# A change to a kernel

A Trainium2 kernel in raw Bass. Each change is traced through the code before it is run; then its result is given, and at the end why.

## The inputs

From the reference program:

~~~python
D_MODEL = 1024
BATCH = 1
SEQ = 1024
DEPTH = 1
DEC_BATCH = 8
DEC_SEQ = 8
PAST_LEN = 2048
PAGE_SIZE = 128
D_ATTN = D_MODEL // 2
D_CONV = D_MODEL - D_ATTN
HEAD_DIM = 64
N_HEADS = D_ATTN // HEAD_DIM
N_KV_HEADS = 2
KV_DIM = N_KV_HEADS * HEAD_DIM
WINDOW = 128
BLOCK = 128
CONV_WIDTH = 31
CONV_GROUPS = 8
MEM_LEN = 256
MEM_HEADS = 4
MEM_HEAD_DIM = D_MODEL // MEM_HEADS
N_GROUPS = 4
EXPERTS_PER_GROUP = 8
N_EXPERTS = N_GROUPS * EXPERTS_PER_GROUP
TOP_K = 2
D_EXPERT = D_MODEL // 4
D_IN = D_ATTN + 2 * KV_DIM + 2 * D_CONV
EPS = 1e-6
NEG_INF = -1e30
kernel_name = 'hymba_swa_conformer_hmoe_step'
~~~

The reference program's inputs, by name, type and shape:

~~~text
x_prompt: float32 [1, 1024, 1024]
x_sample: float32 [8, 8, 1024]
cache_swa_k: float32 [1, 8, 128, 2, 64]
cache_swa_v: float32 [1, 8, 128, 2, 64]
state_conv: float32 [1, 8, 30, 512]
cache_mem_k: float32 [1, 8, 256, 4, 256]
cache_mem_v: float32 [1, 8, 256, 4, 256]
mem_prompt: float32 [1, 256, 1024]
norm_mix_g: float32 [1, 1024]
w_in: float32 [1, 1024, 1792]
q_norm_g: float32 [1, 64]
k_norm_g: float32 [1, 64]
attn_sinks: float32 [1, 8]
conv_dw_w: float32 [1, 31, 512]
conv_dw_b: float32 [1, 512]
conv_ln_g: float32 [1, 512]
conv_ln_b: float32 [1, 512]
w_out: float32 [1, 1024, 1024]
norm_xa_g: float32 [1, 1024]
norm_mem_g: float32 [1, 1024]
w_mq: float32 [1, 1024, 1024]
w_mk: float32 [1, 1024, 1024]
w_mv: float32 [1, 1024, 1024]
mq_norm_g: float32 [1, 256]
mk_norm_g: float32 [1, 256]
w_mo: float32 [1, 1024, 1024]
norm_ffn_g: float32 [1, 1024]
w_router_group: float32 [1, 1024, 4]
b_router_group: float32 [1, 4]
w_router_expert: float32 [1, 1024, 32]
b_router_expert: float32 [1, 32]
w_exp_gate: float32 [1, 32, 1024, 256]
w_exp_up: float32 [1, 32, 1024, 256]
w_exp_down: float32 [1, 32, 256, 1024]
~~~

## The kernel

This version passes the check below. Parts that the changes do not touch are left out, as marked.

~~~python
import numpy as np
import concourse.bass as bass
from concourse import mybir
from contextlib import ExitStack
D = 1024
DC = D // 128
SEQ, DEC_B, DEC_T = 1024, 8, 8
NS = DEC_B * DEC_T
NTOK = SEQ + NS
HEADS, HD, KVH = 8, 64, 2
CONV, TAPS = 512, 31
CC = CONV // 128
# ... lines 13 to 17 left out
NT = 9
# ... lines 19 to 69 left out
def rows_of(s):
    return NS if s == 0 else 128
def build(nc, i, o):
# ... lines 73 to 78 left out
    with ctx:
# ... lines 80 to 85 left out
        G = sb("G", 12800)
        cst = sb("cst", 256)
        ident, meanw = cst[:, 0:128], cst[:, 128:256]
# ... lines 89 to 103 left out
        st = sb("st", 96)
# ... lines 105 to 122 left out
        XR = [view(G, 4096 + 1024 * r, D) for r in range(4)]
        Z = view(G, 8192, D)
        HT = view(G, 9216, DC, 128)
        QN = view(G, 10240, 512)
        QT = view(G, 10752, 4, 128)
        KT = [view(G, 11264 + 128 * r, 128) for r in range(3)]
        VV = [view(G, 11648 + 128 * r, 128) for r in range(3)]
        KN = view(G, 12032, 128)
# ... lines 131 to 133 left out
        PT = view(W, RMO + 2048, 2, HEADS, 128)
        PTS = view(W, RMO + 2048, 2, KVH, 4 * NS)
# ... lines 136 to 210 left out
        B = [ctx.enter_context(nc.psum_tensor(f"bank{k}", [128, 512], f32)) for k in range(8)]
# ... lines 212 to 225 left out
        M = {n: sem(n) for n in """c_in memg_in small_in bc_in win_in wout_in wmq_in wmo_in dist_in wr_in skv_in rconst_in
            moved_out vec_tdone vec_ready mhalf_ready mean_eps
            x_sq x_rs z_ready zt_done ht_ready
            mk_done mv_done mk_sq mk_ssq mk_rs mk_normed mkn_ready mv_ready mkt_done mktA_ready mktD_ready mem_out
            pq_done pub_done qn_ready kn_ready v_ready kvu_out
            ub_sig u_ready qT_done uT_done kT_done qT_ready uT_ready kT_ready
            skt_done skt_ready qp2_zero qp2_ready sst_done sst_ready
            sc_done s_ready nm_ready s_exp p_ready ptA_done ptD_done ptA_ready ptD_ready pvA_done pvD_done otA_ready ot2D_ready
# ... lines 234 to 239 left out
        AFTER, ALIAS = {}, {}
        for name, (first, count) in {
            "q2_sq": ("mk_sq", 4),
            "q2_ssq": ("qk_ssq", 2 + 2 * NT),
# ... lines 244 to 246 left out
            "q2T_ready": ("qT_ready", NT),
            "sc2_done": ("sc_done", 4 * NT),
            "s2_exp": ("s_exp", 9 * NT),
            "nm2_ready": ("nm_ready", NT),
# ... lines 251 to 258 stand in the diff
            "mo_done": ("wo_done", 2 * NT),
            "x2_ready": ("x1_ready", 2 * NT),
            "mq_done": ("pq_done", NT),
            "den_ready": ("vec_ready", 3),
            "ln_scaled": ("mktA_ready", 2),
            "qk_ssq": ("mk_ssq", 2),
# ... lines 265 to 301 left out
        x_in, x1_in, x1_out, x2_out = ring("x_in", 4), ring("x1_in", 4), ring("x1_out", 4), ring("x2_out", 4)
# ... lines 303 to 307 left out
            g, j = n // PER_PASS - 1, 3 * (n % PER_PASS - 2)
            return [] if g < 0 or g >= PASSES - 1 or j < 0 else [2 * NT * g + j + c for c in range(3)]
        def bc(ap, n, axis):
# ... lines 311 to 316 stand in the diff
            if isinstance(e, int):
                g, up, dn = i["w_exp_gate"][0, e], i["w_exp_up"][0, e], i["w_exp_down"][0, e]
            else:
# ... lines 320 to 337 left out
        def _(sp):
# ... lines 339 to 342 left out
            sp.dma_start(XR[0], mem[0:128, :]).then_inc(x_in[0], 16)
# ... lines 344 to 346 left out
            sp.dma_start(XR[1], mem[128:256, :]).then_inc(x_in[1], 16)
# ... lines 348 to 361 left out
            for s in range(2):
                sp.dma_start(XR[s + 2][0:rows_of(s), :], x_rows(s)).then_inc(x_in[s + 2], 16)
# ... lines 364 to 386 left out
            for it in range(NT + 2):
                s1, s3 = it, it - 2
                if s3 >= 0:
                    sp.wait_ge(M["x1_ready"], 2 * s3 + 2)
                    k = (s3 + 2) % 4
                    sp.dma_start(tok_rows(x1_d, s3), XR[k][0:rows_of(s3), :]).then_inc(x1_out[k], 16)
                if 2 <= it + 2 < NT:
# ... lines 394 to 398 left out
                    sp.dma_start(XR[k], x_rows(it + 2)).then_inc(x_in[k], 16)
                if s1 == 0:
                    sp.wait_ge(M["kn_ready"], 1)
                    sp.wait_ge(M["v_ready"], 1)
                    sp.wait_ge(M["u_ready"], 1)
                    for b in range(DEC_B):
                        rows = slice(b * DEC_T, (b + 1) * DEC_T)
                        sp.dma_start(o["swa_k_s"][0, b, 128 - DEC_T:128].rearrange("t h d -> t (h d)"), KN[rows, :]).then_inc(M["kvu_out"], 16)
                        sp.dma_start(o["swa_v_s"][0, b, 128 - DEC_T:128].rearrange("t h d -> t (h d)"), VV[0][rows, :]).then_inc(M["kvu_out"], 16)
                        sp.dma_start(o["conv_s"][0, b, PAST - DEC_T:PAST], U[rows, :]).then_inc(M["kvu_out"], 16)
                if s1 == NT - 1:
                    sp.wait_ge(M["kn_ready"], NT)
                    sp.wait_ge(M["v_ready"], NT)
                    sp.wait_ge(M["u_ready"], NT)
                    sp.dma_start(o["swa_k_p"][0, 0].rearrange("t h d -> t (h d)"), KN).then_inc(M["kvu_out"], 16)
                    sp.dma_start(o["swa_v_p"][0, 0].rearrange("t h d -> t (h d)"), VV[(NT - 1) % 3]).then_inc(M["kvu_out"], 16)
# ... lines 415 to 419 left out
                if s1 == 3:
                    sp.wait_ge(M["pvA_done"], 1)
                    sp.wait_ge(M["pvD_done"], 1)
                    sp.wait_ge(M["s_ready"], 8)
                    load_rows(sp, w_mq, i["w_mq"][0], M["wmq_in"])
                if s3 == 6 or s3 == 7:
                    s = s3 - 6
                    sp.wait_ge(x1_out[s], 32)
                    sp.dma_start(XR[s][0:rows_of(s), :], tok_rows(x1_d, s)).then_inc(x1_in[s], 16)
# ... lines 429 to 435 left out
            for it in range(NT + 2):
# ... lines 437 to 445 left out
                if 2 <= it + 2 < NT:
# ... lines 447 to 449 left out
                    sp.dma_start(XR[k], tok_rows(x1_d, it + 2)).then_inc(x1_in[k], 16)
# ... lines 451 to 458 left out
                if 0 <= s2 < NT:
                    sp.wait_ge(M["x2_ready"], AFTER["x2_ready"] + 2 * s2 + 2)
                    if s2 <= 4:
                        sp.dma_start(tok_rows(x2_d, s2), XR[s2 % 4][0:rows_of(s2), :]).then_inc(x2_out[s2 % 4], 16)
# ... lines 463 to 504 left out
        def _(pool):
# ... lines 506 to 514 left out
            def norm_x(n, rows):
                pool.wait_ge(M["x_sq"], n + 1)
                rsqrt(st[0:rows, n % 2:n % 2 + 1], st[0:rows, 2 + n % 2:3 + n % 2], "x_rs", 1.0 / D)
            norm_x(0, 128)
            pool.wait_ge(M["mk_ssq"], 1)
            rsqrt(st[:, 4:8], st[:, 8:12], "mk_rs", 1.0 / MHD)
            norm_x(1, 128)
# ... lines 522 to 527 stand in the diff
                    n = rows_of(s3)
                    pool.wait_ge(M["lnr_ready"], s3 + 1)
                    rsqrt(st[0:n, 90:91], st[0:n, 91:92], "ln_rs", 1.0)
                if s1 < NT:
# ... lines 532 to 538 stand in the diff
            pool.wait_ge(M["wo_done"], 2 * NT)
            pool.memset(PTP, 0.0).then_inc(M["ptp_zero"], 1)
            for it in range(NT + 2):
                s1, s2, s3 = it, it - 1, it - 2
# ... lines 543 to 550 left out
                if s1 + 1 < NT:
                    norm_x(s1 + NT + 3, rows_of(s1 + 1))
# ... lines 553 to 596 left out
        def _(pe):
            pe.wait_ge(M["c_in"], 16)
            pe.wait_ge(M["memg_in"], 16)
            pe.transpose(B[6][:, 0:8], STAGE[0:8, :], ident[0:8, 0:8]).then_inc(M["vec_tdone"], 1)
            def turn_z(n, rows, banks=(1, 0)):
                pe.wait_ge(M["z_ready"], n + 1)
                if n >= 1:
                    pe.wait_ge(M["ht_ready"], 2 * n)
                for half in range(2):
# ... lines 606 to 608 left out
                    mm.then_inc(M["zt_done"], 1)
# ... lines 610 to 623 left out
            for m in range(2):
                turn_z(m, 128)
                pe.wait_ge(M["ht_ready"], 2 * m + 2)
# ... lines 627 to 635 left out
                if m == 0:
# ... lines 637 to 639 left out
                    for c in range(CC):
                        mm = pe.transpose(B[6][:, 64 + 32 * c:64 + 32 * c + TAPS], DWS[0:TAPS, c * 128:(c + 1) * 128], ident[0:TAPS, 0:TAPS])
# ... lines 642 to 657 left out
                for half in range(2):
                    for c in range(4):
                        k = 4 * half + c
                        mm = pe.transpose(B[6 + half][:, c * 128:(c + 1) * 128], MK_N[:, k // 2, (k % 2) * 128:(k % 2) * 128 + 128], ident)
                    mm.then_inc(M["mkt_done"], 1)
            pe.wait_ge(M["mktA_ready"], 2)
            pe.wait_ge(M["mktD_ready"], 2)
            for it in range(NT + 2):
                s1, s2, s3 = it, it - 1, it - 2
# ... lines 667 to 674 stand in the diff
                if 0 <= s2 < NT:
                    n2 = rows_of(s2)
                    pe.wait_ge(M["qn_ready"], s2 + 1)
                    if s2 == 0:
# ... lines 679 to 684 stand in the diff
                    pe.wait_ge(M["u_ready"], s2 + 1)
                    if s2 >= 2:
                        pe.wait_ge(M["ln_scaled"], AFTER["ln_scaled"] + s2 - 1)
# ... lines 688 to 698 stand in the diff
                            for kv in range(KVH):
                                part = slice(64 * kv, 64 * kv + 64)
                                lhs = QTS[part, b, :, :].rearrange("p j t -> p (j t)")
                                pe.matmul(B[2 + kv][rows, at:at + 128], lhs, SKT[part, b, :], start=True, stop=True)
                                mm = pe.matmul(B[2 + kv][rows, at + 128:at + 192], lhs, KT[0][part, 0:n2], start=True, stop=True)
                                if b == DEC_B - 1:
                                    mm.then_inc(M["sc_done"], 2)
                    else:
                        for j in range(4):
                            for kt in ([0] if s2 >= 2 else []) + [1]:
                                for kv in range(KVH):
                                    part = slice(64 * kv, 64 * kv + 64)
                                    at = 256 * (j % 2) + 128 * kt
                                    mm = pe.matmul(B[2 + 2 * kv + j // 2][:, at:at + 128], QT[part, j, :], KT[(s2 - 1 + kt) % 3][part, :], start=True, stop=True)
                                    if kt and j % 2 == 1:
                                        mm.then_inc(M["sc_done"], 1)
# ... lines 715 to 724 left out
                if s1 < NT:
                    pe.wait_ge(M["ht_ready"], 2 * (s1 + 3))
# ... lines 727 to 730 left out
                    project(B[2], 0, 512, w_in, n1).then_inc(M["pq_done"], 1)
                    if s2 >= 0:
                        pe.wait_ge(M["s_ready"], 8 * s2 + (6 if s2 else 8))
                    project(B[3], 512, 768, w_in, n1).then_inc(M["pkv_done"], 1)
                    if s3 >= 0:
                        ln_variance(s3)
                    project(B[4], 1280, 1792, w_in, n1).then_inc(M["pub_done"], 1)
# ... lines 738 to 741 left out
                    project(B[5], 768, 1280, w_in, n1).then_inc(M["pua_done"], 1)
# ... lines 743 to 756 left out
                if 0 <= s2 < NT:
                    pt = PTS if s2 == 0 else PT
                    kts = [1] if s2 == 1 else [0, 1]
                    seen = 0 if s2 == 0 else 2 * s2 - (1 if s2 >= 2 else 0)
                    pe.wait_ge(M["p_ready"], s2 + 1)
                    if s1 < NT:
                        pe.wait_ge(M["ht_ready"], 2 * (s1 + 3))
                    if s3 >= 1:
                        pe.wait_ge(M["x1_ready"], 2 * s3)
                    for k, kt in enumerate(kts):
                        keys = slice(kt * 128, kt * 128 + (n2 if s2 == 0 and kt else 128))
                        nk = keys.stop - keys.start
                        if k:
                            pe.wait_ge(M["ub_sig"], min(s1 + 1, NT))
                        for h in range(2 if s2 == 0 else 4):
                            src = SS[:, 0, h, keys] if s2 == 0 else S[:, h, keys]
                            mm = pe.transpose(B[4 * k][0:nk, h * 128:(h + 1) * 128], src, ident)
                        mm.then_inc(M["ptA_done"], 1)
                        for h in range(2 if s2 == 0 else 4):
                            src = SS[:, 1, h, keys] if s2 == 0 else S[:, 4 + h, keys]
                            mm = pe.transpose(B[6 if k else 1][0:nk, h * 128:(h + 1) * 128], src, ident)
                        mm.then_inc(M["ptD_done"], 1)
                if 0 <= s3:
                    if s3 == 0:
                        pe.wait_ge(M["wout_in"], 48)
# ... lines 782 to 789 stand in the diff
                        for c in range(8):
                            lhs = OT[:, c, 0:n3] if c < 4 else CT[:, c - 4, 0:n3]
# ... lines 792 to 799 stand in the diff
                            pe.matmul(B[6][part, 0:4 * NS], VV[0][0:n2, part], pt[0:n2, 1, kv, :], start=True, stop=False, skip_group_check=True)
                        for b in range(DEC_B):
                            cols = slice(32 * b, 32 * b + 32)
                            for part, kv in halves:
                                mm = pe.matmul(B[6][part, cols], SV[:, b, part], pt[:, 0, kv, cols], start=False, stop=(b == DEC_B - 1), skip_group_check=True)
                                if b == DEC_B - 1:
                                    mm.then_inc(M["pvD_done" if kv else "pvA_done"], 1)
                    else:
                        for k, kt in enumerate(kts):
                            for part, kv in halves:
                                mm = pe.matmul(B[6][part, :], VV[(s2 - 1 + kt) % 3][:, part], pt[:, kt, 4 * kv:4 * kv + 4, :], start=(k == 0), stop=(kt == 1), skip_group_check=True)
                                if kt == 1:
                                    mm.then_inc(M["pvD_done" if kv else "pvA_done"], 1)
            def turn_memory(b):
                pe.wait_ge(mk_in[b % 2], 16 * (b // 2 + 1))
                for mt in range(2):
                    for half, (got, done) in enumerate((("mkbA_ready", "mkb_tA"), ("mkbD_ready", "mkb_tD"))):
# ... lines 817 to 819 left out
                        for c in range(4):
                            k = 4 * half + c
                            mm = pe.transpose(bank[:, c * 128:(c + 1) * 128], MKB[b % 2][:, mt, k * 128:(k + 1) * 128], ident)
# ... lines 823 to 837 left out
            for it in range(NT + 3):
                s1, s2, s3, s4 = it, it - 1, it - 2, it - 3
                if s1 < NT:
                    n1 = rows_of(s1)
                    if s1 >= 2:
                        pe.wait_ge(M["pt2A_ready"], AFTER["pt2A_ready"] + s1 - 1)
                        pe.wait_ge(M["pt2D_ready"], AFTER["pt2D_ready"] + s1 - 1)
# ... lines 845 to 848 left out
                if 0 <= s2 < NT:
                    n2 = rows_of(s2)
# ... lines 851 to 861 left out
                    if s2 == 0:
                        pe.wait_ge(M["q2T_ready"], AFTER["q2T_ready"] + 2)
                        pe.wait_ge(M["qp2_ready"], DEC_B)
                        pe.wait_ge(M["ht_ready"], 2 * (s1 + NT + 3))
# ... lines 866 to 878 left out
                if s1 < NT:
                    pe.wait_ge(M["ht_ready"], 2 * (s1 + NT + 3))
# ... lines 881 to 885 left out
                    project(B[4], 0, 512, w_mq, n1).then_inc(M["mq_done"], 1)
# ... lines 887 to 893 left out
                if s1 < NT:
                    project(B[5], 512, 1024, w_mq, n1).then_inc(M["mq_done"], 1)
                if 0 <= s2 < NT:
# ... lines 897 to 910 left out
                    pe.wait_ge(M["pt2A_ready"], AFTER["pt2A_ready"] + s2 + 1)
                    pe.wait_ge(M["pt2D_ready"], AFTER["pt2D_ready"] + s2 + 1)
# ... lines 913 to 1047 left out
        def _(act):
            act.wait_ge(M["vec_tdone"], 1)
            act.activation(cvec[:, 0:8], B[6][:, 0:8], ACT.Copy).then_inc(M["vec_ready"], 1)
            def sum_sq(n, rows, src):
                act.activation(JUNK[0:rows, :], src[0:rows, :], ACT.Square, accum_out=st[0:rows, n % 2:n % 2 + 1]).then_inc(M["x_sq"], 1)
            act.wait_ge(x_in[0], 16)
            sum_sq(0, 128, XR[0])
            for m in range(2):
                for half in range(2):
                    act.wait_ge(M["mk_done"], 2 * m + half + 1)
                    if half == 0:
                        act.wait_ge(M["zt_done"], 2 * m + 2)
                    act.activation(Z[:, 512 * half:512 * half + 512], B[2 + half][:, :], ACT.Square).then_inc(M["mk_sq"], 1)
                if m == 0:
                    act.wait_ge(M["vec_tdone"], 2)
                    act.activation(cvec[:, 8:NV], B[6][:, 8:NV], ACT.Copy).then_inc(M["vec_ready"], 1)
                    act.activation(view(dwT, 0, CC, TAPS), B[6][:, 64:192].rearrange("p (c t) -> p c t", c=CC)[:, :, 0:TAPS], ACT.Copy).then_inc(M["vec_ready"], 1)
                act.wait_ge(x_in[m + 1], 16)
                act.wait_ge(M["x_sq"], m + 1)
                sum_sq(m + 1, 128 if m == 0 else rows_of(0), XR[m + 1])
                for half in range(2):
                    act.wait_ge(M["mv_done"], 2 * m + half + 1)
                    act.activation(MV[:, m, 512 * half:512 * half + 512], B[4 + half][:, :], ACT.Copy).then_inc(M["mv_ready"], 1)
                act.wait_ge(M["mkt_done"], 2 * m + 1)
                act.activation(MKT[:, 0:4, m * 128:(m + 1) * 128], B[6][:, :].rearrange("p (c t) -> p c t", c=4), ACT.Copy).then_inc(M["mktA_ready"], 1)
                act.wait_ge(M["mkn_ready"], m + 1)
# ... lines 1074 to 1083 stand in the diff
                    src = B[6][:, :].rearrange("p (j t) -> p j t", j=4)[:, :, 0:n2]
                    if s2 == 0:
                        act.activation(QTS.rearrange("p b j t -> p j b t"), src.rearrange("p j (b t) -> p j b t", t=DEC_T), ACT.Copy, scale=cvec[:, V_GQ:V_GQ + 1]).then_inc(M["qT_ready"], 1)
                    else:
                        act.activation(QT, src, ACT.Copy, scale=cvec[:, V_GQ:V_GQ + 1]).then_inc(M["qT_ready"], 1)
                    act.wait_ge(M["uT_done"], s2 + 1)
                    src = B[7][:, :].rearrange("p (c t) -> p c t", c=CC)
                    if s2 == 0:
                        act.activation(UTS[:, :, :, PAST:PAST + DEC_T], src[:, :, 0:n2].rearrange("p c (b t) -> p c b t", t=DEC_T), ACT.Copy).then_inc(M["uT_ready"], 1)
                    else:
                        act.wait_ge(M["conv_tap"], CC * TAPS * max(s2 - 1, 1))
                        act.wait_ge(M["halo"], s2)
                        act.activation(UT[s2 % 2][:, :, PAST:PAST + 128], src, ACT.Copy).then_inc(M["uT_ready"], 1)
                    act.wait_ge(M["nm_ready"], s2 + 1)
                    c0, c1 = key_range(s2)
                    for h in range(4 if s2 == 0 else HEADS):
                        sh = SS[:, h // 2, h % 2, :] if s2 == 0 else S[:, h, c0:c1]
                        act.activation(sh, sh, ACT.Exp, bias=st[:, 50 + h:51 + h], scale=SCALE,
                                       accum_out=st[:, 58 + h:59 + h]).then_inc(M["s_exp"], 2 if s2 == 0 else 1)
                    nh = 4 if s2 == 0 else HEADS
                    act.activation(st[:, 74:74 + nh], st[:, 66:66 + nh], ACT.Exp).then_inc(M["s_exp"], 1)
                if 0 <= s3:
                    n3 = rows_of(s3)
                    act.wait_ge(M["xc_ready"], s3 + 1)
                    act.activation(TMP[:, 0:CC * n3], Y[s3].rearrange("p c t -> p (c t)"), ACT.Square).then_inc(M["ln_sq"], 1)
# ... lines 1109 to 1122 left out
                if s1 < NT:
                    n1 = rows_of(s1)
# ... lines 1125 to 1129 left out
                    act.activation(U[0:n1, :], B[4][0:n1, :], ACT.Sigmoid).then_inc(M["ub_sig"], 1)
                    if s1 == 0:
                        for half in range(2):
                            act.wait_ge(M["skt_done"], half + 1)
                            act.activation(SKT[:, 4 * half:4 * half + 4, :], B[6 + half][:, :].rearrange("p (b t) -> p b t", b=4), ACT.Copy).then_inc(M["skt_ready"], 1)
                        act.wait_ge(M["mktA_ready"], 2)
                        act.wait_ge(M["mktD_ready"], 2)
                        for g in range(2):
                            act.wait_ge(M["sst_done"], g + 1)
                            for b in range(4):
                                a = act.activation(UTS[:, :, 4 * g + b, 0:PAST],
                                                   B[1 - g][:, :].rearrange("p (c t) -> p c t", c=CC)[:, :, PAST * b:PAST * b + PAST], ACT.Copy)
                            a.then_inc(M["sst_ready"], 1)
                if 0 <= s2 < NT:
                    pt = PTS if s2 == 0 else PT
                    kts = [1] if s2 == 1 else [0, 1]
                    seen = 0 if s2 == 0 else 2 * s2 - (1 if s2 >= 2 else 0)
                    for k, kt in enumerate(kts):
                        nk = n2 if s2 == 0 and kt else 128
                        act.wait_ge(M["ptA_done"], seen + k + 1)
                        if k == 0 and s2 >= 1:
                            act.wait_ge(M["pvD_done"], s2)
                        if s2 == 0:
# ... lines 1153 to 1158 stand in the diff
                    act.wait_ge(M["pkv_done"], AFTER["pkv_done"] + s1 + 1)
                    if s1 >= 1:
                        act.wait_ge(M["kT_done"], s1)
# ... lines 1162 to 1177 stand in the diff
                if 0 <= s2 < NT:
                    act.wait_ge(M["pvA_done"], s2 + 1)
                    act.wait_ge(M["pvD_done"], s2 + 1)
                    if s2 >= 1:
                        act.wait_ge(M["wo_done"], 2 * s2)
                        act.activation(OT, B[6][:, :].rearrange("p (j t) -> p j t", j=4), ACT.Copy).then_inc(M["otA_ready"], 1)
                    else:
                        act.activation(OT[:, :, 0:NS].rearrange("p j (b t) -> p b j t", t=DEC_T),
                                       B[6][:, 0:4 * NS].rearrange("p (b j t) -> p b j t", b=DEC_B, j=4), ACT.Copy).then_inc(M["otA_ready"], 1)
                if it == NT + 1:
                    act.wait_ge(x1_in[0], 16)
                    act.wait_ge(M["ptD_done"], 2 * NT - 1)
                    sum_sq(NT + 2, rows_of(0), XR[0])
            for it in range(NT + 2):
                s1, s2, s3 = it, it - 1, it - 2
                if 0 <= s3:
                    n3 = rows_of(s3)
                    act.wait_ge(M["x2_ready"], AFTER["x2_ready"] + 2 * s3 + 2)
                    act.activation(SQ2[0:n3, :], XR[s3 % 4][0:n3, :], ACT.Square, accum_out=st[0:n3, 40:41]).then_inc(M["z3_sq"], 1)
                if s2 == 0:
                    for b in range(DEC_B):
                        for mt in range(2):
# ... lines 1200 to 1202 left out
                            act.activation(MKTB[b % 2][:, 0:4, mt * 128:(mt + 1) * 128], B[4 if mt == 0 else 0][:, :].rearrange("p (c t) -> p c t", c=4), ACT.Copy).then_inc(M["mkbA_ready"], 1)
                if 0 <= s2 < NT:
                    n2 = rows_of(s2)
# ... lines 1206 to 1208 left out
                    if s2 == 0:
                        for g in range(2):
                            act.activation(S2S[:, g, :], B[2][:, 256 * g:256 * g + 256], ACT.Exp, bias=st[:, 50 + g:51 + g], scale=MSCALE,
                                           accum_out=st[:, 58 + g:59 + g]).then_inc(M["s2_exp"], 2)
                    for h in range(MH if s2 else 0):
                        act.activation(S2[0:n2, h, :], B[2 + h // 2][0:n2, 256 * (h % 2):256 * (h % 2) + 256], ACT.Exp, bias=st[0:n2, 50 + h:51 + h], scale=MSCALE,
                                       accum_out=st[0:n2, 58 + h:59 + h]).then_inc(M["s2_exp"], 1)
# ... lines 1216 to 1218 left out
                    if s2 == 0:
# ... lines 1220 to 1223 left out
                        a.then_inc(M["pt2A_ready"], 1)
                        act.wait_ge(M["oT_done"], 1)
                        dst, src = gather_ot(0)
                        act.activation(dst, src, ACT.Copy).then_inc(M["ot2A_ready"], 1)
                    else:
                        act.activation(PT2[:, 0, :, 0:n2], B[0][:, :].rearrange("p (h t) -> p h t", h=4)[:, :, 0:n2], ACT.Copy).then_inc(M["pt2A_ready"], 1)
                        act.wait_ge(M["pv2A_done"], AFTER["pv2A_done"] + s2)
                        act.wait_ge(M["mo_done"], AFTER["mo_done"] + 2 * s2)
                        act.activation(OT2[:, 0:4, 0:n2], B[6][:, :].rearrange("p (c t) -> p c t", c=4)[:, :, 0:n2], ACT.Copy).then_inc(M["ot2A_ready"], 1)
                if s1 < NT:
                    n1 = rows_of(s1)
                    act.wait_ge(M["zt_done"], 2 * (s1 + NT + 3))
                    for half in range(2):
                        act.wait_ge(M["mq_done"], AFTER["mq_done"] + 2 * s1 + half + 1)
                        act.activation(Z[0:n1, 512 * half:512 * half + 512], B[4 + half][0:n1, :], ACT.Square).then_inc(M["q2_sq"], 1)
                if s1 + 1 < NT:
                    nxt = s1 + 1
                    act.wait_ge(x1_in[nxt % 4], 16 * (nxt // 4 + 1))
                    if s3 >= 0:
                        act.wait_ge(M["z3_sq"], AFTER["z3_sq"] + s3 + 1)
                    act.wait_ge(M["x_sq"], nxt + NT + 2)
                    act.activation(SQ2[0:rows_of(nxt), :], XR[nxt % 4][0:rows_of(nxt), :], ACT.Square,
                                   accum_out=st[0:rows_of(nxt), (nxt + NT + 2) % 2:(nxt + NT + 2) % 2 + 1]).then_inc(M["x_sq"], 1)
# ... lines 1247 to 1249 left out
            def expert_step(n):
# ... lines 1251 to 1254 left out
                act.activation(AT[p], B[4 + p][:, 0:256].rearrange("p (c t) -> p c t", c=2), ACT.Copy).then_inc(M["at_ready"], 1)
# ... lines 1256 to 1258 left out
                act.activation(YB[p][:, 0:512], B[6][:, :], ACT.Copy).then_inc(M["yb_readyA"], 1)
# ... lines 1260 to 1262 left out
            with act.Fori(1, OVER) as n:
                with act.If(total > n):
# ... lines 1265 to 1267 left out
                    act.activation(AT[0], B[4][:, 0:256].rearrange("p (c t) -> p c t", c=2), ACT.Copy).then_inc(M["over_atr"], 1)
                    act.wait_ge(y_out[0], n * 16 + 8 * NE)
                    act.wait_ge(M["over_dn"], AFTER["over_dn"] + n * 2 - 1)
                    act.activation(YB[0][:, 0:512], B[6][:, :], ACT.Copy).then_inc(M["over_yA"], 1)
        @block.vector
        def _(dve):
# ... lines 1274 to 1280 left out
            def norm_z(n, rows, src):
                dve.wait_ge(M["x_rs"], n + 1)
                if n >= 1:
                    dve.wait_ge(M["zt_done"], 2 * n)
                dve.tensor_scalar(Z[0:rows, :], src[0:rows, :], st[0:rows, 2 + n % 2:3 + n % 2], None, ALU.mult).then_inc(M["z_ready"], 1)
            def take_hT(n, rows, v, banks=(1, 0)):
                for half in range(2):
                    dve.wait_ge(M["zt_done"], 2 * n + half + 1)
                    src = B[banks[half]][:, :].rearrange("p (c t) -> p c t", c=4)[:, :, 0:rows]
                    dve.tensor_tensor(HT[:, 4 * half:4 * half + 4, 0:rows], src, gain(v + 4 * half, 4, rows), ALU.mult).then_inc(M["ht_ready"], 1)
            link(dve.memset(LG[:, :], 0.0))
            dve.wait_ge(x_in[0], 16)
            norm_z(0, 128, XR[0])
            for m in range(2):
# ... lines 1295 to 1301 left out
                dve.tensor_reduce(st[:, 4:8], Z.rearrange("p (h d) -> p h d", h=MH), X, ALU.add).then_inc(M["mk_ssq"], 1)
# ... lines 1303 to 1340 left out
            for it in range(NT + 2):
                s1, s2, s3 = it, it - 1, it - 2
                if s1 < NT:
                    n1 = rows_of(s1)
                    if s1 >= 1:
                        dve.wait_ge(M["pua_done"], AFTER["pua_done"] + s1)
# ... lines 1347 to 1359 stand in the diff
                    if s2 == 0:
                        dve.wait_ge(M["skv_in"], 80)
                        link(dve.tensor_tensor(JSINK, sink_bc[:, :].rearrange("p (k j) -> p k j", k=KVH), bc(JROW, KVH, 1), ALU.mult))
# ... lines 1363 to 1368 left out
                    if s2 == 0:
                        for kv in range(KVH):
                            dve.wait_ge(M["sc_done"], 2 * kv + 2)
                            dve.tensor_tensor(SS[:, kv], B[2 + kv][:, :].rearrange("p (g k) -> p g k", g=2)[:, :, 0:192], DIST_S[:, kv], ALU.add).then_inc(M["s_ready"], 4)
                    else:
                        for k, h in enumerate((0, 1, 4, 5, 2, 3, 6, 7)):
                            if k % 2 == 0:
                                dve.wait_ge(M["sc_done"], 4 * s2 + k // 2 + 1)
# ... lines 1377 to 1395 left out
                if 0 <= s2 < NT:
# ... lines 1397 to 1403 left out
                    pt = PTS if s2 == 0 else PT
                    kts = [1] if s2 == 1 else [0, 1]
                    seen = 0 if s2 == 0 else 2 * s2 - (1 if s2 >= 2 else 0)
# ... lines 1407 to 1411 left out
                if 0 <= s3:
                    dve.wait_ge(M["ln_rs"], s3 + 1)
                    dve.tensor_scalar(LND[0:n3, 0:n3], ident[0:n3, 0:n3], st[0:n3, 91:92], float(CONV), ALU.mult, ALU.mult).then_inc(M["ln_diag"], 1)
# ... lines 1415 to 1421 left out
                if 0 <= s3:
                    tmp = TMP[:, 0:CC * n3]
                    dve.wait_ge(M["ln_sig"], s3 + 1)
                    if s3 >= 1:
                        dve.wait_ge(M["wo_done"], 2 * s3)
# ... lines 1427 to 1453 stand in the diff
                    if s1:
                        dve.wait_ge(M["qT_done"], s1)
                    for kv in range(2):
                        a = dve.tensor_tensor(qdst[:, kv], B[2][0:n1, 256 * kv:256 * kv + 256].rearrange("p (j d) -> p j d", j=4),
                                              bc(st[0:n1, 22 + 4 * kv:26 + 4 * kv], HD, 2), ALU.mult)
                    a.then_inc(M["qn_ready"], 1)
                    kdst = KN[0:n1, :].rearrange("p (h d) -> p h d", h=KVH)
                    link(dve.tensor_tensor(kdst, B[3][0:n1, 0:128].rearrange("p (h d) -> p h d", h=KVH), bc(st[0:n1, 30:32], HD, 2), ALU.mult))
                    dve.tensor_tensor(kdst, kdst, bc(gk_bc[0:n1, :], KVH, 1), ALU.mult).then_inc(M["kn_ready"], 1)
                if 0 <= s2 < NT:
                    conv_taps(s2, CUTS[4 if s1 < NT else 3], CUTS[5] if s2 else CC * TAPS)
                if 0 <= s3:
                    xr = XR[(s3 + 2) % 4]
# ... lines 1467 to 1532 left out
            for it in range(NT + 3):
                s1, s2, s3, s4 = it, it - 1, it - 2, it - 3
                if s1 < NT:
                    n1 = rows_of(s1)
                    dve.wait_ge(M["mq_done"], AFTER["mq_done"] + 2 * s1) if s1 else dve.wait_ge(M["pua_done"], AFTER["pua_done"] + NT)
                    take_hT(s1 + NT + 2, n1, V_XA)
                if 0 <= s2 < NT:
                    n2 = rows_of(s2)
# ... lines 1541 to 1559 left out
                if 0 <= s3 < NT:
# ... lines 1561 to 1565 left out
                    dve.tensor_scalar(Z3[0:n3, :], XR[s3 % 4][0:n3, :], st[0:n3, 41:42], None, ALU.mult).then_inc(M["z3_ready"], 1)
# ... lines 1567 to 1599 left out
                        dve.tensor_copy(PT2[:, 1, :, 0:n2], B[1][:, :].rearrange("p (h t) -> p h t", h=4)[:, :, 0:n2]).then_inc(M["pt2D_ready"], 1)
# ... lines 1601 to 1789 left out
~~~

## The check

Each version is built for the chip and then run in the instruction-level simulator with its race detector on. The run must end, and the outputs must be finite and agree with the reference within bounds. A version can fail by a data race, a semaphore race, a deadlock, NaN or inf, wrong values, a read of memory that it has not written, or a refusal by the build. The simulator fills memory that was never written with NaN and refuses most reads of bytes that still belong to an earlier tile.

## Change 1, to the kernel above

~~~diff
--- before.py
+++ after.py
@@ -251,8 +251,8 @@
             "p2_ready": ("p_ready", NT),
             "pt2A_done": ("ptA_done", 2 * NT - 1),
             "pt2D_done": ("ptD_done", 2 * NT - 1),
-            "pt2A_ready": ("ptA_ready", 2 * NT - 1),
-            "pt2D_ready": ("ptD_ready", 2 * NT - 1),
+            "pt2A_ready": ("ptA_ready", 3 * NT - 2),
+            "pt2D_ready": ("ptD_ready", NT),
             "pv2A_done": ("pvA_done", NT),
             "pv2D_done": ("pvD_done", NT),
             "ot2A_ready": ("otA_ready", NT),
@@ -311,6 +311,8 @@
             if axis == 2:
                 return ap[:, :, None].to_broadcast([ap.shape[0], ap.shape[1], n])
             return ap[:, None, :].to_broadcast([ap.shape[0], n, ap.shape[1]])
+        def copies_before(s):
+            return 3 * s - (2 if s >= 2 else 0)
         def key_range(s):
             return (0, 192) if s == 0 else (128, 256) if s == 1 else (0, 256)
         def load_expert(eng, e, u, landed):
@@ -522,6 +524,7 @@
             pool.wait_ge(M["mk_ssq"], 2)
             rsqrt(st[:, 4:8], st[:, 8:12], "mk_rs", 1.0 / MHD)
             norm_x(2, rows_of(0))
+            norm_x(3, rows_of(1))
             for it in range(NT + 2):
                 s1, s2, s3 = it, it - 1, it - 2
                 if s3 >= 0:
@@ -532,7 +535,7 @@
                     n = rows_of(s1)
                     pool.wait_ge(M["qk_ssq"], AFTER["qk_ssq"] + 2 * s1 + 2)
                     rsqrt(st[0:n, 12:22], st[0:n, 22:32], "qk_rs", 1.0 / HD)
-                if s1 + 1 < NT:
+                if 0 < s1 and s1 + 1 < NT:
                     norm_x(s1 + 3, rows_of(s1 + 1))
             norm_x(NT + 2, rows_of(0))
             pool.memset(QP2, 0.0).then_inc(M["qp2_zero"], 1)
@@ -667,8 +670,8 @@
                 if s1 < NT:
                     n1 = rows_of(s1)
                     if s1 >= 2:
-                        pe.wait_ge(M["ptA_ready"], 2 * (s1 - 1) - (1 if s1 >= 3 else 0))
-                        pe.wait_ge(M["ptD_ready"], 2 * (s1 - 1) - (1 if s1 >= 3 else 0))
+                        pe.wait_ge(M["ptA_ready"], copies_before(s1 - 1))
+                        pe.wait_ge(M["ptD_ready"], s1 - 1)
                     if s1:
                         pe.wait_ge(M["u_ready"], s1)
                     turn_z(s1 + 2, n1, (5, 4) if s1 else (1, 0))
@@ -679,6 +682,9 @@
                         pe.wait_ge(M["skt_ready"], 2)
                     else:
                         pe.wait_ge(M["otA_ready"], s2)
+                    pe.wait_ge(M["kn_ready"], s2 + 1)
+                    pe.wait_ge(M["v_ready"], s2 + 1)
+                    pe.transpose(B[3][:, 256:256 + n2], KN[0:n2, :], ident[0:n2, 0:n2]).then_inc(M["kT_done"], 1)
                     for j in range(4):
                         mm = pe.transpose(B[6][:, j * 128:j * 128 + n2], QN[0:n2, j * 128:(j + 1) * 128], ident[0:n2, 0:n2])
                     mm.then_inc(M["qT_done"], 1)
@@ -688,11 +694,10 @@
                     for c in range(CC):
                         mm = pe.transpose(B[7][:, c * 128:c * 128 + n2], U[0:n2, c * 128:(c + 1) * 128], ident[0:n2, 0:n2])
                     mm.then_inc(M["uT_done"], 1)
-                    pe.wait_ge(M["kn_ready"], s2 + 1)
-                    pe.wait_ge(M["v_ready"], s2 + 1)
-                    pe.transpose(B[3][:, 256:256 + n2], KN[0:n2, :], ident[0:n2, 0:n2]).then_inc(M["kT_done"], 1)
                     pe.wait_ge(M["qT_ready"], s2 + 1)
                     pe.wait_ge(M["kT_ready"], s2 + 1)
+                    if s1 < NT:
+                        pe.wait_ge(M["ht_ready"], 2 * (s1 + 3))
                     if s2 == 0:
                         for b in range(DEC_B):
                             rows, at = slice(32 * (b % 4), 32 * (b % 4) + 32), 256 * (b // 4)
@@ -782,8 +787,8 @@
                     pe.wait_ge(M["otA_ready"], s3 + 1)
                     pe.wait_ge(M["ct_ready"], s3 + 1)
                     if 0 <= s2 < NT:
-                        pe.wait_ge(M["ptA_ready"], seen + 1)
-                        pe.wait_ge(M["ptD_ready"], seen + 1)
+                        pe.wait_ge(M["ptA_ready"], copies_before(s2) + 1)
+                        pe.wait_ge(M["ptD_ready"], s2 + 1)
                     elif s3 >= 1:
                         pe.wait_ge(M["x1_ready"], 2 * s3)
                     for half in range(2):
@@ -792,8 +797,8 @@
                             mm = pe.matmul(B[half][0:n3, :], lhs, w_out[:, c, 512 * half:512 * half + 512], start=(c == 0), stop=(c == 7))
                         mm.then_inc(M["wo_done"], 1)
                 if 0 <= s2 < NT:
-                    pe.wait_ge(M["ptA_ready"], seen + len(kts))
-                    pe.wait_ge(M["ptD_ready"], seen + len(kts))
+                    pe.wait_ge(M["ptA_ready"], copies_before(s2 + 1))
+                    pe.wait_ge(M["ptD_ready"], s2 + 1)
                     halves = [(slice(64 * kv, 64 * kv + 64), kv) for kv in range(KVH)]
                     if s2 == 0:
                         for part, kv in halves:
@@ -1074,10 +1079,16 @@
                 act.dma_start(o["mem_k"][0, 0, m * 128:(m + 1) * 128].rearrange("t h d -> t (h d)"), MK_N.rearrange("p h d -> p (h d)")).then_inc(M["mem_out"], 16)
                 act.wait_ge(M["mv_ready"], 2 * m + 2)
                 act.dma_start(o["mem_v"][0, 0, m * 128:(m + 1) * 128].rearrange("t h d -> t (h d)"), MV[:, m, :]).then_inc(M["mem_out"], 16)
+            act.wait_ge(x_in[3], 16)
+            sum_sq(3, rows_of(1), XR[3])
             for it in range(NT + 2):
                 s1, s2, s3 = it, it - 1, it - 2
                 if 0 <= s2 < NT:
                     n2 = rows_of(s2)
+                    act.wait_ge(M["kT_done"], s2 + 1)
+                    if s2 >= 2:
+                        act.wait_ge(M["sc_done"], 4 * (s2 - 1))
+                    act.activation(KT[s2 % 3][:, 0:n2], B[3][:, 256:256 + n2], ACT.Copy).then_inc(M["kT_ready"], 1)
                     act.wait_ge(M["qT_done"], s2 + 1)
                     if s2 == 0:
                         act.wait_ge(M["vec_ready"], 3)
@@ -1153,6 +1164,12 @@
                             act.activation(pt[0:nk, kt, 0, :], B[4 * k][0:nk, 0:256], ACT.Copy).then_inc(M["ptA_ready"], 1)
                         else:
                             act.activation(pt[:, kt, 0:4, :], B[4 * k][:, :].rearrange("p (h t) -> p h t", h=4), ACT.Copy).then_inc(M["ptA_ready"], 1)
+                    if len(kts) == 2:
+                        act.wait_ge(M["ptD_done"], seen + 2)
+                        if s2 == 0:
+                            act.activation(pt[0:n2, 1, 1, :], B[6][0:n2, 0:256], ACT.Copy).then_inc(M["ptA_ready"], 1)
+                        else:
+                            act.activation(pt[:, 1, 4:8, :], B[6][:, :].rearrange("p (h t) -> p h t", h=4), ACT.Copy).then_inc(M["ptA_ready"], 1)
                 if s1 < NT:
                     if s1:
                         act.wait_ge(M["qk_rs"], AFTER["qk_rs"] + s1)
@@ -1162,16 +1179,19 @@
                     for h in range(KVH):
                         a = act.activation(KN[0:n1, HD * h:HD * h + HD], B[3][0:n1, HD * h:HD * h + HD], ACT.Square, accum_out=st[0:n1, 20 + h:21 + h])
                     a.then_inc(M["qk_ssq"], 1)
+                    if s1 >= 3:
+                        act.wait_ge(M["pvA_done"], s1 - 1)
+                        act.wait_ge(M["pvD_done"], s1 - 1)
+                    act.activation(VV[s1 % 3][0:n1, :], B[3][0:n1, 128:256], ACT.Copy).then_inc(M["v_ready"], 1)
                     act.wait_ge(M["pq_done"], s1 + 1)
-                    act.wait_ge(M["zt_done"], 2 * (s1 + 3))
                     for h in range(HEADS):
-                        a = act.activation(Z[0:n1, HD * h:HD * h + HD], B[2][0:n1, HD * h:HD * h + HD], ACT.Square, accum_out=st[0:n1, 12 + h:13 + h])
+                        a = act.activation(QN[0:n1, HD * h:HD * h + HD], B[2][0:n1, HD * h:HD * h + HD], ACT.Square, accum_out=st[0:n1, 12 + h:13 + h])
                     a.then_inc(M["qk_ssq"], 1)
                 if s1 < NT:
                     nxt = s1 + 1
                     if s2 >= 0:
                         act.wait_ge(M["ptD_done"], seen + len(kts))
-                    if nxt < NT:
+                    if 0 < s1 and nxt < NT:
                         act.wait_ge(x_in[(nxt + 2) % 4], 16 * ((nxt + 2) // 4 + 1))
                         src = XR[(nxt + 2) % 4]
                         sum_sq(nxt + 2, rows_of(nxt), src)
@@ -1347,13 +1367,11 @@
                     else:
                         dve.wait_ge(M["mv_done"], 4)
                     take_hT(s1 + 2, n1, V_MIX, (5, 4) if s1 else (1, 0))
+                    if s1 == 0:
+                        norm_z(3, rows_of(1), XR[3])
                 if 0 <= s2 < NT:
                     n2 = rows_of(s2)
                     c0, c1 = key_range(s2)
-                    dve.wait_ge(M["kT_done"], s2 + 1)
-                    if s2 >= 2:
-                        dve.wait_ge(M["sc_done"], 4 * (s2 - 1))
-                    dve.tensor_copy(KT[s2 % 3][:, 0:n2], B[3][:, 256:256 + n2]).then_inc(M["kT_ready"], 1)
                 if 1 <= s3:
                     conv_taps(s3, CUTS[5], CC * TAPS)
                 if 0 <= s2 < NT:
@@ -1427,27 +1445,20 @@
                     dve.wait_ge(M["v_act"], CC * (s3 + 1))
                     dve.tensor_tensor(CT[:, :, 0:n3], Y[s3], tmp.rearrange("p (c t) -> p c t", c=CC), ALU.mult).then_inc(M["ct_ready"], 1)
                 if 0 <= s2 < NT:
-                    for k, kt in enumerate(kts):
-                        nk = n2 if s2 == 0 and kt else 128
-                        dve.wait_ge(M["ptD_done"], seen + k + 1)
-                        if k == 0 and s2 >= 1:
-                            dve.wait_ge(M["pvD_done"], s2)
-                        if s2 == 0:
-                            dve.tensor_copy(pt[0:nk, kt, 1, :], B[6 if k else 1][0:nk, 0:256]).then_inc(M["ptD_ready"], 1)
-                        else:
-                            dve.tensor_copy(pt[:, kt, 4:8, :], B[6 if k else 1][:, :].rearrange("p (h t) -> p h t", h=4)).then_inc(M["ptD_ready"], 1)
+                    dve.wait_ge(M["ptD_done"], seen + 1)
+                    if s2 >= 1:
+                        dve.wait_ge(M["pvD_done"], s2)
+                    if s2 == 0:
+                        dve.tensor_copy(pt[:, 0, 1, :], B[1][:, 0:256]).then_inc(M["ptD_ready"], 1)
+                    else:
+                        dve.tensor_copy(pt[:, kts[0], 4:8, :], B[1][:, :].rearrange("p (h t) -> p h t", h=4)).then_inc(M["ptD_ready"], 1)
                 if s1 < NT:
                     dve.wait_ge(M["ub_sig"], s1 + 1)
                     dve.wait_ge(M["pua_done"], AFTER["pua_done"] + s1 + 1)
                     dve.tensor_tensor(U[0:n1, :], B[5][0:n1, :], U[0:n1, :], ALU.mult).then_inc(M["u_ready"], 1)
-                    dve.wait_ge(M["qk_ssq"], AFTER["qk_ssq"] + 2 * s1 + 1)
-                    if s1 >= 3:
-                        dve.wait_ge(M["pvD_done"], s1 - 1)
-                    dve.tensor_copy(VV[s1 % 3][0:n1, :], B[3][0:n1, 128:256]).then_inc(M["v_ready"], 1)
                     if 0 <= s2 < NT:
                         conv_taps(s2, CUTS[3], CUTS[4])
-                    dve.wait_ge(M["qk_ssq"], AFTER["qk_ssq"] + 2 * s1 + 2)
-                    if s1 + 1 < NT:
+                    if 1 <= s1 and s1 + 1 < NT:
                         norm_z(s1 + 3, rows_of(s1 + 1), XR[(s1 + 3) % 4])
                     dve.wait_ge(M["qk_rs"], AFTER["qk_rs"] + s1 + 1)
                     qdst = QN[0:n1, :].rearrange("p (j k d) -> p k j d", j=4, k=2)
~~~

### Trace

1. Hunks in order.
 - `AFTER`: `pt2A_ready` starts at 3*NT-2 = 25, `pt2D_ready` at NT = 9.
 - `copies_before(s)`: new counting helper.
 - Pool: `norm_x(3)` moves before the loop; trip 0's call is dropped.
 - PE `turn_z` guards: new `ptA_ready`/`ptD_ready` counts.
 - PE: the KN transpose into B[3][:,256:] moves ahead of the QN transposes; an `ht_ready` wait is added before scores.
 - PE w_out and PV guards: new counts.
 - ACT: `sum_sq(3)` hoisted; the KT copy added; the B[6] probability copy added; the VV copy added; the q squares go into QN instead of Z.
 - DVE: `norm_z(3)` hoisted; the KT, VV and second ptD copies removed, with their waits.

2. Counts. ACT makes 3 copies in tile 0 (B[0], B[4], B[6]), 1 in tile 1 (`kts = [1]`), 3 in each later tile. The running totals before tiles 0, 1, 2, 3 and 9 are 0, 3, 4, 7 and 25. `copies_before` gives 0, 3, 6-2=4, 9-2=7 and 27-2=25. DVE makes one copy per tile, 9 in all. Both `AFTER` constants agree. PE at s1=2 asks for 3 and 1, meaning tile 0 finished; at s1=5 it asks for `copies_before(4)`=10 and 4, meaning tiles 0 to 3.

3. Does `copies_before(s2) + 1` free B[0] for w_out? ACT's first copy of a tile is k=0, from B[0]; DVE's only copy is from B[1], counted by s2+1. Both banks are released before `B[half]` is written. PV writes B[6] after `copies_before(s2 + 1)`, which includes ACT's B[6] copy, the third. Since that copy is last on ACT, the full count is required and is asked for.

4. Can ACT's `ptD_done, seen + 2` wait close a cycle? PE's k=1 transposes need `ub_sig`, which ACT raised earlier in the trip by its Sigmoid, and B[0]/B[1] need `x1_ready` of older tiles. PE issues both groups before the w_out waits, so ACT is released. DVE's single copy follows `ct_ready`, which PE needs for w_out, while PE has already issued `ptD_done`. No cycle.

5. PT overwrite: ACT writes pt[:,1,4:8,:] after its own `pvD_done, s2` wait at k=0, so PV of tile s2-1 has read it. In tile 0 the slices are pt[0:64,1,1,:], exactly those read by `pt[0:n2, 1, kv, :]`. DVE writes pt[:,0,1,:] there, and `kts[0]` in later tiles; in tile 1 that is index 1, which is the only index PV reads.

6. KT copy. PE transposes into B[3] after `kn_ready` (DVE's last B[3] read) and `v_ready` (ACT's read). ACT waits `kT_done, s2+1`, copies, and raises `kT_ready`; scores rewrite B[3] only after it. Reuse: KT[s2%3] held tile s2-3, last read in scores of tile s2-2; `sc_done` 4*(s2-1) covers tiles 0 to s2-2, tile 0 giving 2+2. For s2=4 that is 12, three tiles. Holds.

7. What did the old DVE `kT_ready` order silently? DVE raised it after `take_hT`, which reads B[5] and B[4]; scores write B[4] and B[5]. With ACT raising it, that order would vanish, but `pe.wait_ge(M["ht_ready"], 2 * (s1 + 3))` now stands before scores. At s1=NT there is no `take_hT`, and PE has passed `copies_before(s2+1)` of tile NT-2, so B[4] is free. B[5]'s other reader is covered by `u_ready`. B[2] was released by `kn_ready`, issued after the qdst reads.

8. Did DVE lose an order by dropping `kT_done`? DVE writes KN after `qk_rs`, which follows `qk_ssq` of ACT, whose KN squares follow `kT_done, s1`. DVE rewrites S after `sc_done`; PE issued those scores after the previous tile's transposes of S, and by the Trainium skill's TensorE page matmuls start and complete in program order. Both orders survive.

9. VV. VV[s1%3] held tile s1-3, last read by PV of tile s1-2; waits of s1-1 on `pvA_done` and `pvD_done` cover it. PE raised those at the end of the previous trip, so no deadlock. For VV[0] at s1=3 the `kvu_out` DMA also reads; the wait for it is not printed in either engine, but U and KN are overwritten at s1=1 under the same semaphore. B[3]: ACT reads V, then DVE reads K after `qk_rs`, which needs ACT's later squares. No concurrent read of that bank.

10. QN as scratch. PE reads QN of tile s2 until `qT_done, s2+1`, which ACT waited for earlier in the trip. DVE writes the real QN after `qk_rs`, after the squares. The removed `zt_done` and second `qk_ssq` waits protected Z scratch, which no longer exists here.

11. Hoisted row norm. SP loads XR[3] straight after XR[2], so ACT's `x_in[3], 16` wait ends. `st` column 1 was read by Pool's `norm_x(1)`: ACT passed `zt_done, 4` at m=1, which needs `z_ready, 2`, hence `x_rs, 2`. Pool writes column 3 after `x_sq, 4`, hence after `norm_z(1)` read it, by the same chain. `norm_z(3)` waits `zt_done, 6`, so Z was turned. PE's `turn_z(3)` waits `z_ready, 4`. Trip 1 continues with n=4, so no number is skipped or repeated.

12. JUNK: does `sum_sq(3)` overwrite `sum_sq(2)`'s output unordered? No `x_sq, 3` wait is printed before it. Between them ACT waits on `mv_ready, 4`, raised by a later ACT instruction; the queue is strict FIFO, and increments on the last of several activations are used throughout as covering the earlier ones. This closes on that in-order completion. JUNK's place is not printed; the later `ptD_done` waits suggest it overlaps S. SS is first written by DVE after its own `norm_z(3)`, which follows `x_sq, 4`.

13. Legality: ACT reads PSUM and writes SBUF in plain copies; the new views match the removed DVE ones in shape, and all names exist where used (`seen`, `n2`, `pt`, `kts`).

14. Weighing. No certain fault was found; the remaining doubts are hidden waits using the old counts, and JUNK's overlap at the earlier time. The riskiest access is scores into B[4]/B[5] after `kT_ready` changed engines, closed by the added `ht_ready` wait. The forecast is a pass.

Verdict before the run: it passes the check (chance of passing: 82 in 100).

### Result

The version passed the check. It also gave the right result on a Trainium2 chip.

## Why change 1 passed

A near version failed with a semaphore race:

~~~text
SemaphoreRace: Activation (I-5403) increments semaphore 162:ptD_ready from 4 to 5 and is not ordered after PE (I-1826)'s wait for it >= 4, which can be met by DVE (I-7208) (incremented it to 4) and also by this update: on hardware the wait may pass after either.
~~~

From that version to this one:

~~~diff
--- before.py
+++ after.py
@@ -252,6 +252,6 @@
             "pt2A_done": ("ptA_done", 2 * NT - 1),
             "pt2D_done": ("ptD_done", 2 * NT - 1),
-            "pt2A_ready": ("ptA_ready", 2 * NT - 1),
-            "pt2D_ready": ("ptD_ready", 2 * NT - 1),
+            "pt2A_ready": ("ptA_ready", 3 * NT - 2),
+            "pt2D_ready": ("ptD_ready", NT),
             "pv2A_done": ("pvA_done", NT),
             "pv2D_done": ("pvD_done", NT),
@@ -312,4 +312,6 @@
                 return ap[:, :, None].to_broadcast([ap.shape[0], ap.shape[1], n])
             return ap[:, None, :].to_broadcast([ap.shape[0], n, ap.shape[1]])
+        def copies_before(s):
+            return 3 * s - (2 if s >= 2 else 0)
         def key_range(s):
             return (0, 192) if s == 0 else (128, 256) if s == 1 else (0, 256)
@@ -669,6 +671,6 @@
                     n1 = rows_of(s1)
                     if s1 >= 2:
-                        pe.wait_ge(M["ptA_ready"], 2 * (s1 - 1) - (1 if s1 >= 3 else 0))
-                        pe.wait_ge(M["ptD_ready"], 2 * (s1 - 1) - (1 if s1 >= 3 else 0))
+                        pe.wait_ge(M["ptA_ready"], copies_before(s1 - 1))
+                        pe.wait_ge(M["ptD_ready"], s1 - 1)
                     if s1:
                         pe.wait_ge(M["u_ready"], s1)
@@ -786,6 +788,6 @@
                     pe.wait_ge(M["ct_ready"], s3 + 1)
                     if 0 <= s2 < NT:
-                        pe.wait_ge(M["ptA_ready"], seen + 1)
-                        pe.wait_ge(M["ptD_ready"], seen + 1)
+                        pe.wait_ge(M["ptA_ready"], copies_before(s2) + 1)
+                        pe.wait_ge(M["ptD_ready"], s2 + 1)
                     elif s3 >= 1:
                         pe.wait_ge(M["x1_ready"], 2 * s3)
@@ -796,6 +798,6 @@
                         mm.then_inc(M["wo_done"], 1)
                 if 0 <= s2 < NT:
-                    pe.wait_ge(M["ptA_ready"], seen + len(kts))
-                    pe.wait_ge(M["ptD_ready"], seen + len(kts))
+                    pe.wait_ge(M["ptA_ready"], copies_before(s2 + 1))
+                    pe.wait_ge(M["ptD_ready"], s2 + 1)
                     halves = [(slice(64 * kv, 64 * kv + 64), kv) for kv in range(KVH)]
                     if s2 == 0:
@@ -1166,7 +1168,7 @@
                         act.wait_ge(M["ptD_done"], seen + 2)
                         if s2 == 0:
-                            act.activation(pt[0:n2, 1, 1, :], B[6][0:n2, 0:256], ACT.Copy).then_inc(M["ptD_ready"], 1)
+                            act.activation(pt[0:n2, 1, 1, :], B[6][0:n2, 0:256], ACT.Copy).then_inc(M["ptA_ready"], 1)
                         else:
-                            act.activation(pt[:, 1, 4:8, :], B[6][:, :].rearrange("p (h t) -> p h t", h=4), ACT.Copy).then_inc(M["ptD_ready"], 1)
+                            act.activation(pt[:, 1, 4:8, :], B[6][:, :].rearrange("p (h t) -> p h t", h=4), ACT.Copy).then_inc(M["ptA_ready"], 1)
                 if s1 < NT:
                     if s1:
~~~

The easiest place to break is the count on `ptD_ready`. The change hands one B[6] copy per two-part tile from DVE to ACT, beside DVE's remaining B[1] copy. Here ACT's copy ends `.then_inc(M["ptA_ready"], 1)`, so `ptA_ready` has only ACT as incrementer and `ptD_ready` only DVE. PE's `ptA_ready` waits are built on `copies_before`, whose values run 0, 3, 4, 7, ... 25; its `ptD_ready` waits use `s1 - 1` and `s2 + 1`, reaching 9. Each value can be met by one instruction only.

The near version put ACT's copy on `ptD_ready`. Tile 0 gave 1 and 2, tile 1 gave 3, tile 2 DVE's 4 and ACT's 5. PE's wait for at least 4 is `seen + 1` with s2 = 2 and seen = 3, before w_out writes `B[half]`; none of the near version's other `ptD_ready` waits asks for 4. ACT's copy follows waits for `ptA_done`, `pvD_done` and `ptD_done`, which PE raises before that wait, so none of them orders the copy after DVE's copy or after PE's wait. ACT could supply the 4, and w_out could overwrite B[1] before DVE read it. The rule behind the message: an increment that can also meet a wait that did not count it must be ordered after that wait or after the increments that the wait counted.

The kernel before the change used the same `seen + 1`, but DVE alone raised `ptD_ready`, in queue order. This version passed the simulator and gave the right result on a chip; no chip run of the near version is shown.

The trace in hindsight. Steps 2 and 3 decided it: three ACT copies and one DVE copy per two-part tile, totals 0, 3, 4, 7, 25 and 9, and separate counts releasing B[0] and B[1]. They recount correctly. The trace never states outright that each of the two semaphores has a single incrementing engine, the point the near run turns on.

Step 9 leaves the `kvu_out` wait to unprinted lines, step 12 guesses JUNK's overlap with S, and step 14 leaves hidden waits on the old counts open. The pass shows no fault there in the simulated run.

To carry over. When one of several copies moves to another engine, check that its increment goes to a semaphore raised only by that engine, or is ordered, for every wait it could meet early, after that wait or after the increments that the wait counted; then recount each wait and each starting offset.
